# A change to a kernel

A Trainium2 kernel in raw Bass. Each change is traced through the code before it is run; then its result is given, and at the end why.

## The inputs

From the reference program:

~~~python
D_MODEL = 1024
BATCH = 1
SEQ = 512
DEPTH = 1
D_G = D_MODEL // 4
N_GROUPS = 5
D_MIX = N_GROUPS * D_G
N_SUB = 4
HEAD_DIM = D_G // N_SUB
CONV_A = 3
CONV_D = 31
CHUNK = 128
POOL_WINDOWS = (2, 4, 8, 16)
MEM_LEN = 256
LN_EPS = 1e-5
DEEPNORM_ALPHA = (2.0 * DEPTH) ** 0.25
DEEPNORM_BETA = (8.0 * DEPTH) ** -0.25
SPLIT_SIZES = (D_G, D_G, D_G, D_G, D_G, D_G, D_G, D_G, D_G, D_MIX)
D_IN = sum(SPLIT_SIZES)
SPLIT_OFFSETS = tuple(int(o) for o in np.cumsum(SPLIT_SIZES)[:-1])
DEPTH_2 = 2
N_MIXERS = 2
N_MLSTM = (DEPTH_2 + 1) // 2
N_HGRN = DEPTH_2 // 2
CHUNK_2 = 64
M_HEADS = 8
M_DV = D_MODEL // M_HEADS
M_DQK = M_DV // 2
M_QK = M_HEADS * M_DQK
M_V = M_HEADS * M_DV
M_PROJ = 2 * M_QK + 2 * M_V + 2 * M_HEADS
CONV_K = 4
IGATE_CAP = 15.0
HG_EXPAND = 128
HG_HEADS = D_MODEL // HG_EXPAND
HG_DK = HG_EXPAND
HG_DV = D_MODEL // HG_HEADS
HG_PROJ = 2 * HG_HEADS * HG_DK + 2 * D_MODEL
D_FF = 2816
N_EXPERTS = 8
TOP_K = 2
D_FF_EXPERT = D_FF // 2
EPS = 1e-6
NEG = -1e30
def setup_inputs(seed=0):
    out = dict(first_inputs(seed))
    for name, value in second_inputs(seed + 1).items():
        if name != "x":
            out[name + "_2"] = value
    return out
def setup_inputs(seed=0):
    import zlib
    import numpy as np
    out = dict(_drawn_inputs(seed))
    spreads = {}
    factors = {'mem': 3.363,
     'sg_ln_g': 8.0,
     'sg_ln_b': 8.0,
     'sg_b': 4.582,
     'pool_scale': 3.612,
     'cc_dw_b': 8.0,
     'cc_ln_g': 6.406,
     'cc_ln_b': 6.761,
     'w_kv': 3.581,
     'norm1_w_2': 5.624,
     'norm2_w_2': 3.582,
     'final_norm_w_2': 8.894,
     'm_i_bias_2': 8.0,
     'm_conv_b_2': 55.938,
     'm_norm_w_2': 8.0,
     'h_norm_w_2': 8.0}
    for name, (base, spread) in spreads.items():
        noise = np.random.default_rng([zlib.crc32(name.encode()), seed]).standard_normal(out[name].shape)
        drawn = base * np.exp(spread * noise) if base else spread * noise
        out[name] = __import__('jax').numpy.asarray(drawn.astype(out[name].dtype))
    for name, factor in factors.items():
        out[name] = (out[name] * factor).astype(out[name].dtype)
    return out
~~~

## The kernel

This version passes the check below. Parts that the changes do not touch are left out, as marked.

~~~python
from contextlib import ExitStack
import concourse.bass as bass
from concourse import mybir
F32 = mybir.dt.float32
U32 = mybir.dt.uint32
ALU = mybir.AluOpType
ACT = mybir.ActivationFunctionType
AX = mybir.AxisListType.X
P = 128
S = 512
ST = S // P
D = 1024
KD = D // P
DG = 256
MEM = 256
TAPS_A, TAPS_D, TAPS_M = 3, 31, 4
HEADS = 8
# ... lines 18 to 20 left out
KE = FFE // P
EXPERTS = 8
ALPHA = 2.0 ** 0.25
SLOTS = 8
SLOT = 11 * P
BANKS = 4
# ... lines 27 to 30 left out
CAPS = (CAP, 192, 160, 160, 144, 128, 128, 128)
FIRST = tuple(sum(CAPS[:r]) for r in range(EXPERTS))
# ... lines 33 to 43 left out
def columns(table):
    at, out = 0, {}
# ... lines 46 to 51 left out
class Link:
    def __init__(self, sem):
        self.sem, self.n = sem, 0
    def on(self, eng):
        def step(ins):
            self.n += 1
            ins.then_inc(self.sem, 1)
            eng.wait_ge(self.sem, self.n)
            return ins
        return step
class Stream:
    def __init__(self):
        self.uses, self.last, self.done = [0] * SLOTS, [0] * SLOTS, 0
    def place(self, n, kt, dram, order=None):
        plan = Plan()
        plan.order = order or list(range(n))
        plan.n, plan.kt, plan.dram = n, kt, dram
        plan.done = self.done
        plan.uses = list(self.uses)
        plan.free = list(self.last)
# ... lines 72 to 78 left out
def rows(i, n):
    return slice(i * n, (i + 1) * n)
class Chip:
    def __init__(self, nc, ctx):
        self.nc, self.ctx = nc, ctx
        sb = self.sb
        self.X = sb("x_res", [P, KD, S])
        self.HN = sb("x_norm", [P, KD, S])
        self.A = sb("act", [P, 32, S])
        self.W = sb("work", [P, 18, S])
        self.ring = sb("ring", [P, SLOTS, SLOT])
        self.par = sb("par", [P, NPAR])
        self.cst = sb("cst", [P, NCST])
        self.ones128 = sb("ones128", [P, P])
        self.ones256 = sb("ones256", [P, P])
        self.ones1024 = sb("ones1024", [P, P])
        self.ones = sb("ones", [P, P])
        self.lvl = sb("lvl", [P, 8, P], U32)
        self.sel = sb("sel", [HEADS, HEADS, P])
        self.sgw = sb("sgw", [P, 4, P])
        self.sgb = sb("sgb", [P, 2, P])
# ... lines 100 to 105 stand in the diff
        self.small = sb("small", [P, 64])
        self.table = sb("table", [P, 3 * ST + GATHERS + 1 + EXPERTS], U32)
        self.rank_caps = sb("rank_caps", [P, EXPERTS])
        self.rank_first = sb("rank_first", [P, EXPERTS])
        self.zero = sb("zero", [EXPERTS, PASSES * ROWS // EXPERTS], U32)
        self.w12 = sb("w12", [P, 2 * ST])
        dram = lambda n, shape, dt=F32: nc.dram_tensor(n, shape, dt, kind="Internal").ap()
        self.d_tokens = dram("tokens_of_expert", (PASSES * ROWS, 1), U32)
        self.d_rows = dram("normed_rows", (S, D))
        self.d_result = dram("expert_rows", (PASSES * ROWS, D))
        self.ps = ctx.enter_context(nc.psum_tensor("banks", [P, 8, S], F32))
        self.loaded = [self.sem(f"slot{s}_loaded") for s in range(SLOTS)]
        self.blocks_done = self.sem("blocks_done")
        self.evac = self.sem("blocks_out")
        self.vlink, self.alink, self.glink, self.plink = (Link(self.sem(n)) for n in
                                                          ("dve_step", "act_step", "pool_step", "pe_step"))
        self.norm_in, self.norm_mean, self.norm_cent, self.norm_sq, self.norm_var, self.norm_std = (
            self.sem(n) for n in ("norm_in", "norm_mean", "norm_centred", "norm_squared", "norm_var", "norm_std"))
        self.norms = self.means = self.waited = 0
        self.rms_sq, self.rms_sum, self.rms_stat, self.rms_std, self.rms_inv, self.rms_spread, self.rms_half, \
            self.hn_ready = (self.sem(n) for n in (
# ... lines 127 to 129 left out
        self.stored = self.sem("stored")
    def sb(self, name, shape, dt=F32):
        return self.ctx.enter_context(self.nc.sbuf_tensor("sb_" + name, shape, dt))
    def sem(self, name):
        return self.ctx.enter_context(self.nc.semaphore(name))
    def p(self, name, i=None, n=1):
        a, b = PCOL[name]
        return self.par[:, a:b] if i is None else self.par[:, a + i:a + i + n]
    def c(self, name):
        a, b = CCOL[name]
        return self.cst[:, a:b]
def load_first(m, sp, plan):
    w = plan.kt * P
    for s in range(min(SLOTS, plan.n)):
        if plan.free[s]:
            sp.wait_ge(m.blocks_done, plan.free[s])
        sp.dma_start(m.ring[:, s, 0:w], plan.dram[plan.order[s]]).then_inc(m.loaded[s], 16)
def load_rest(m, sp, plan):
# ... lines 148 to 163 left out
def product(m, pe, plan, block, loop=True, after=None, first=None):
    def one(b, s, use, block=block):
# ... lines 166 to 183 left out
def by_features(m, act, kt, ready=None):
# ... lines 185 to 192 left out
def by_tokens(m, act, kt, tiles):
# ... lines 194 to 200 left out
class Norm:
    def __init__(self, m, v, ones, sq, std, eps, centred, waits=True, bank=4):
# ... lines 203 to 205 left out
        self.k, self.mean_k, self.in_k = m.norms, centred and m.means, waits and m.waited
        self.v, self.ones, self.sq, self.std, self.eps, self.bank = v, ones, sq, std, eps, bank
        self.n = v.shape[1]
    def pe(self, m, pe):
        bank, nt = m.ps[:, self.bank, :], self.n
# ... lines 211 to 217 left out
        bank = m.ps[:, self.bank + 1, :]
# ... lines 219 to 221 left out
    def act(self, m, act):
        self.square(m, act)
        self.root(m, act)
    def square(self, m, act):
        if self.mean_k:
            act.wait_ge(m.norm_cent, self.mean_k)
        elif self.in_k:
            act.wait_ge(m.norm_in, self.in_k)
        m.nc.scalar.activation(self.sq, self.v, ACT.Square).then_inc(m.norm_sq, 1)
    def root(self, m, act):
        act.wait_ge(m.norm_var, self.k)
        m.nc.scalar.activation(self.std, m.ps[:, self.bank + 1, :], ACT.Sqrt, bias=self.eps).then_inc(m.norm_std, 1)
    def dve(self, m, dve):
        if self.mean_k:
            dve.wait_ge(m.norm_mean, self.mean_k)
            mean = m.ps[:, self.bank, :].unsqueeze(1).broadcast_to([P, self.n, S])
            m.nc.vector.tensor_tensor(self.v, self.v, mean, ALU.subtract).then_inc(m.norm_cent, 1)
        dve.wait_ge(m.norm_std, self.k)
        m.vlink.on(dve)(m.nc.vector.reciprocal(self.std, self.std))
    def spread(self, n=None):
        return self.std.unsqueeze(1).broadcast_to([P, n or self.n, S])
# ... lines 243 to 246 left out
        self.scale, self.shift = scale_of(m, layer, half), shift_of(m, layer, half)
        self.sq = m.W[:, 8:10, :]
        self.acc = m.W[:, 10, :]
        self.std, self.inv = m.small[:, 40:40 + ST], m.small[:, 44:44 + ST]
    def square(self, m, act, k, x, bias=0.0):
        if k >= 2:
            act.wait_ge(m.rms_sum, self.sums + k - 1)
        m.nc.scalar.activation(self.acc if k == 0 else self.sq[:, k % 2, :], x, ACT.Square,
                               bias=bias).then_inc(m.rms_sq, 1)
    def add(self, m, pool, k):
        pool.wait_ge(m.rms_sq, self.base + k + 1)
        if k:
            pool.wait_ge(m.rms_sum, self.sums + k)
            m.nc.gpsimd.tensor_tensor(self.acc, self.acc, self.sq[:, k % 2, :], ALU.add).then_inc(m.rms_sum, 1)
        else:
            pool.sem_inc(m.rms_sum, 1)
    def stat(self, m, pe, parts):
        for n, (part, sem, count) in enumerate(parts):
# ... lines 265 to 269 left out
    def stat_of_sums(self, m, pe):
        self.stat(m, pe, [(self.acc, m.rms_sum, self.sums + KD - 1),
                          (self.sq[:, (KD - 1) % 2, :], m.rms_sq, self.base + KD)])
    def root(self, m, act):
        act.wait_ge(m.rms_stat, self.i)
        m.nc.scalar.activation(self.std, m.ps[:, 6, 0:ST], ACT.Sqrt, bias=m.c("eps6")).then_inc(m.rms_std, 1)
    def invert(self, m, dve):
        dve.wait_ge(m.rms_std, self.i)
        m.nc.vector.reciprocal(self.inv, self.std).then_inc(m.rms_inv, 1)
    def spread(self, m, pe):
        pe.wait_ge(m.rms_inv, self.i)
        for t in range(ST):
            last = m.nc.tensor.matmul(m.ps[:, 7, rows(t, P)], self.inv[:, t:t + 1].broadcast_to([P, P]), m.c("ident"),
                                      start=True, stop=True)
        last.then_inc(m.rms_spread, 1)
    def scale_tiles(self, m, dve):
        dve.wait_ge(m.rms_spread, self.i)
        for k in range(KD):
            m.nc.vector.scalar_tensor_tensor(m.HN[:, k, :], m.X[:, k, :], self.scale(k), m.ps[:, 7, :], ALU.mult,
                                             ALU.mult).then_inc(m.rms_half, 1)
    def shift_tiles(self, m, act):
        for k in range(KD):
            act.wait_ge(m.rms_half, self.base + k + 1)
            m.nc.scalar.activation(m.HN[:, k, :], m.HN[:, k, :], ACT.Identity,
                                   bias=self.shift(k)).then_inc(m.hn_ready, 1)
    def need(self, m, pe):
        return lambda k: pe.wait_ge(m.hn_ready, self.base + k + 1)
def give(eng, ins, sem, count):
    ins.then_inc(sem, 1)
    eng.wait_ge(sem, count)
DA, DGT, XC, XA, BA, CA, V, U, Q, GATE = 0, 2, 4, 6, 8, 10, 12, 14, 16, 18
# ... lines 301 to 309 left out
        def _(sp):
            sp.dma_start(m.memT, a["memT"]).then_inc(m.s_mem, 16)
            load_first(m, sp, m.plans["kv"])
            sp.dma_start(m.X[:], a["xT"]).then_inc(m.s_x, 16)
# ... lines 314 to 330 left out
        def _(dve):
            step = m.vlink.on(dve)
            for t, v in ((m.ones128, 1 / P), (m.ones256, 1 / DG), (m.ones1024, 1 / D), (m.ones, 1.0)):
                step(nc.vector.memset(t[:], v))
# ... lines 335 to 350 left out
def stage_project(m):
    nc, A, W = m.nc, m.A, m.W
# ... lines 353 to 358 left out
    m.conv = W[:, 10:12, :]
    with nc.Block() as block:
        @block.sync
        def _(sp):
            load_first(m, sp, inn)
            load_rest(m, sp, inn)
            load_first(m, sp, out)
        @block.tensor
        def _(pe):
            pe.wait_ge(m.s_mem, 16)
            keys, values = by_features(m, m.memT, KD), by_tokens(m, m.memT, KD, 2)
            turn = iter((keys, keys, values, values))
# ... lines 371 to 383 left out
        def _(pool):
            for n in range(2 * 6 * KD * D // COND):
                if n >= CHUNKS:
                    pool.wait_ge(chunk_used, n - CHUNKS + 1)
                pool.dma_start(chunk[n % CHUNKS], m.cond_w[n]).then_inc(chunk_in[n % CHUNKS], 16)
        @block.scalar
        def _(act):
# ... lines 391 to 399 left out
            for b in range(inn.n):
                act.wait_ge(m.blocks_done, inn.done + b + 1)
                how = (ACT.Sigmoid if DGT <= b < XC else ACT.Gelu_apprx_tanh if V <= b < Q else
# ... lines 403 to 405 left out
        def _(dve):
# ... lines 407 to 421 left out
            def take(c):
                n = COND // P
                step(nc.vector.tensor_tensor(m.mod[:, rows(c, n)], m.ps[:, 4 + c % 2, 0:n],
                                             m.p("ada_b")[:, rows(c, n)], ALU.add))
# ... lines 426 to 471 left out
            for layer in range(2):
                for half, w in ((0, "norm1"), (1, "norm2")):
                    at = layer * 48 + half * 24 + 8
# ... lines 475 to 477 left out
def stage_mix(m):
    nc, A, W, ps = m.nc, m.A, m.W, m.ps
# ... lines 480 to 482 left out
    sq, std, pooled = A[:, XC:XC + 2, :], A[:, XA, :], W[:, 12:14, :]
    prob = A[:, 2:4, :].rearrange("p a (b c) -> p (a b) c", c=MEM)
    prT = A[:, 0:2, :]
    norm_v = Norm(m, v, m.ones256[:], sq, std, m.c("eps5"), True, waits=False)
    norm_c = Norm(m, m.conv, m.ones256[:], sq, std, m.c("eps5"), True, waits=False)
    mx, nmx, rs, ri = (m.small[:, rows(i, 4)] for i in range(4))
    (vn_ready, vt_ready, vt_out, mixed, mixed_used, conv_ready, conv_act, pw_done, pool_done, score, score_top, probs,
     probs_scaled, pt_ready, pt_out, pv_done, masked, y_out) = (m.sem("mix_" + n) for n in (
         "v_normed", "v_turned", "v_turned_out", "gating", "gating_used", "conv_normed", "conv_silu", "pointwise",
         "pooled", "scores", "score_max", "exp", "probs", "probs_turned", "probs_turned_out", "attended", "masked",
         "attended_out"))
    with nc.Block() as block:
        @block.gpsimd
        def _(pool):
# ... lines 497 to 502 stand in the diff
            norm_c.pe(m, pe)
            pe.wait_ge(vn_ready, 1)
            for c in range(ST):
                for f in range(2):
                    last = nc.tensor.transpose(ps[:, 6 + c // 2, (c % 2) * DG + f * P:(c % 2) * DG + f * P + P],
                                               v[:, f, rows(c, P)], m.c("ident"))
            last.then_inc(vt_ready, 1)
            pe.wait_ge(vt_out, 1)
            pe.wait_ge(masked, 4)
            for h in range(4):
                lo = 64 * (h % 2)
# ... lines 514 to 526 left out
            for h in range(4):
                lo = 64 * (h % 2)
                pe.wait_ge(mixed_used, 1 + 0 * h)
                if h:
                    pe.wait_ge(probs, h)
# ... lines 532 to 548 left out
        def _(act):
# ... lines 550 to 555 left out
            for f in range(2):
                last = nc.scalar.activation(m.conv[:, f, :], m.conv[:, f, :], ACT.Silu, bias=m.p("cc_b", f),
                                            scale=m.p("cc_g", f))
# ... lines 559 to 561 left out
            for h in range(4):
                act.wait_ge(score_top, h + 1)
                for t in range(ST):
                    last = nc.scalar.activation(prob[:, t, :], ps[:, t // 2, rows(t % 2, MEM)], ACT.Exp,
                                                bias=nmx[:, t:t + 1], scale=0.125, accum_out=rs[:, t:t + 1])
# ... lines 567 to 613 left out
def stage_out(m):
    nc, X, ps = m.nc, m.X, m.ps
    plan = m.plans["out"]
    rms = m.norm_after["out"]
    total, sq = m.W[:, 12, :], m.W[:, 13:15, :]
    std, inv = m.small[:, 48:48 + ST], m.small[:, 52:52 + ST]
    summed, mean, centred, squared, stat, rooted, inverse, spread, scaled, shifted = (m.sem("ln_" + n) for n in (
        "summed", "mean", "centred", "squared", "stat", "std", "inverse", "spread", "scaled", "shifted"))
    with nc.Block() as block:
        @block.sync
        def _(sp):
            load_rest(m, sp, plan)
            load_first(m, sp, m.plans["m_in"])
# ... lines 627 to 662 left out
        def _(dve):
            for b in range(plan.n):
                dve.wait_ge(m.blocks_done, plan.done + b + 1)
                nc.vector.scalar_tensor_tensor(X[:, b, :], X[:, b, :], ALPHA, ps[:, b % BANKS, :], ALU.mult,
                                               ALU.add).then_inc(m.evac, 1)
            dve.wait_ge(mean, 1)
            for k in range(KD):
                nc.vector.tensor_tensor(X[:, k, :], X[:, k, :], ps[:, 4, :], ALU.subtract).then_inc(centred, 1)
            dve.wait_ge(rooted, 1)
            nc.vector.reciprocal(inv, std).then_inc(inverse, 1)
            dve.wait_ge(spread, 1)
# ... lines 674 to 679 left out
        def _(act):
            nc.scalar.preload_act_table(ACT.Sqrt)
            for k in range(KD):
# ... lines 683 to 685 left out
                nc.scalar.activation(sq[:, k % 2, :], X[:, k, :], ACT.Square).then_inc(squared, 1)
            act.wait_ge(stat, KD)
            nc.scalar.activation(std, ps[:, 5, 0:ST], ACT.Sqrt, bias=m.c("eps5")).then_inc(rooted, 1)
            for k in range(KD):
                act.wait_ge(scaled, k + 1)
                rms.square(m, act, k, X[:, k, :], m.p("ln_b", k))
            rms.root(m, act)
def shift_of(m, layer, half):
    return lambda i: m.mod[:, layer * 48 + half * 24 + i:layer * 48 + half * 24 + i + 1]
def scale_of(m, layer, half):
# ... lines 696 to 761 stand in the diff
            one = W[0:HEADS, 12, :]
            step(nc.vector.memset(one, 1.0))
            step(nc.vector.tensor_tensor_scan(out=g["m"], data0=one, data1=g["t"], initial=0.0, op0=ALU.mult,
                                              op1=ALU.add))
            give(dve, nc.vector.scalar_tensor_tensor(g["i"], g["i"], 15.0, g["m"], ALU.mult, ALU.subtract),
# ... lines 767 to 876 stand in the diff
    with nc.Block() as block:
        @block.sync
        def _(sp):
            load_rest(m, sp, plan)
            if nxt:
                load_first(m, sp, m.plans[nxt])
        @block.tensor
        def _(pe):
            parts = [by_features(m, act_in[:, h * kt:(h + 1) * kt, :], kt) for h in range(halves)]
            turn = iter(parts * plan.n)
            product(m, pe, plan, lambda bank, w: next(turn)(bank, w))
            norm.stat_of_sums(m, pe)
            norm.spread(m, pe)
        @block.vector
        def _(dve):
            for b in range(plan.n):
                dve.wait_ge(m.blocks_done, plan.done + b + 1)
                x = m.X[:, b // halves, :]
                nc.vector.scalar_tensor_tensor(x, m.ps[:, b % BANKS, :], gate(b // halves), x, ALU.mult,
                                               ALU.add).then_inc(m.evac, 1)
                if halves > 1:
                    dve.wait_ge(m.evac, plan.done + b + 1)
            norm.invert(m, dve)
        @block.scalar
        def _(act):
            nc.scalar.preload_act_table(ACT.Sqrt)
            for k in range(KD):
                act.wait_ge(m.evac, plan.done + (k + 1) * halves)
                norm.square(m, act, k, m.X[:, k, :])
            norm.root(m, act)
        @block.gpsimd
        def _(pool):
            for k in range(KD - 1):
                norm.add(m, pool, k)
def stage_ffn(m):
    nc, A, W, ps = m.nc, m.A, m.W, m.ps
    plan = m.plans["ffn_up"]
    norm = m.norm_after["m_out"]
    silu, = (m.sem("ffn_silu"),)
    pairs = SLOTS // 2
    with nc.Block() as block:
        @block.sync
        def _(sp):
            load_rest(m, sp, plan)
            load_first(m, sp, m.plans["ffn_down"])
        @block.tensor
        def _(pe):
            product(m, pe, plan, by_features(m, m.HN, KD), first=by_features(m, m.HN, KD, norm.need(m, pe)))
        turns, rest = divmod(plan.n // 2, pairs)
        @block.scalar
        def _(act):
            norm.shift_tiles(m, act)
            def one(j, s):
                act.wait_ge(m.blocks_done, j * 2 + (plan.done + 1))
                out = j * 2 + (plan.done - 2)
                act.wait_ge(m.evac, out)
                nc.scalar.activation(W[:, s % 2, :], ps[:, 2 * s % BANKS, :], ACT.Silu).then_inc(silu, 1)
# ... lines 934 to 939 left out
        def _(dve):
            norm.scale_tiles(m, dve)
            def one(j, s):
                dve.wait_ge(silu, j + 1)
                dve.wait_ge(m.blocks_done, j * 2 + (plan.done + 2))
                out = A[:, bass.ds(j, 1), :] if not isinstance(j, int) else A[:, j:j + 1, :]
                nc.vector.tensor_tensor(out, W[:, s % 2:s % 2 + 1, :], ps[:, (2 * s + 1) % BANKS:(2 * s + 1) % BANKS + 1, :],
                                        ALU.mult).then_inc(m.evac, 2)
# ... lines 948 to 950 left out
            for s in range(rest):
                one(turns * pairs + s, s)
LEVELS = 8
LN_EDGE = 2.0 ** -60
F_FLOOR = 1e-30
CROSS = [(0, 1), (2, 3), (1, 2), (1, 3), (0, 2), (0, 3)]
# ... lines 957 to 963 stand in the diff
    norm = m.norm_after["ffn_down"]
    at = {name: b for b, name in enumerate(H_BLOCKS)}
    out_of = lambda kind, h: plan.done + at[kind, h] + 1
    lb, oml, ex = m.small[:, 16:24], m.small[:, 24:32], m.small[:, 32:40]
    lb_in, lb_exp, both, log_in, log_out, b_ready = (m.sem("h_" + n) for n in (
        "lb_in", "lb_exp", "sigmoids", "log_in", "logs", "sums"))
    t_ready, e_ready, q_ready, k_ready, level_done, level_out, edge_in, cross_in, cross_done, cross_out, \
        head_done = (m.sem("hh_" + n) for n in (
            "diff", "decay", "q", "k", "level", "level_out", "edge_decay", "cross_in", "cross", "cross_out", "head"))
# ... lines 973 to 976 left out
    H = A[:, 24:32, :]
# ... lines 978 to 980 left out
    norms = [Norm(m, A[:, h:h + 1, :], m.ones128[:], H[:, 6:7, :], H[:, 7, :], m.c("eps6"), False, bank=6)
             for h in range(HEADS)]
    VALUES, BETWEEN, NORMED = 3, 5, 6
    with nc.Block() as block:
        @block.sync
        def _(sp):
            load_rest(m, sp, plan)
            load_first(m, sp, m.plans["h_out"])
        @block.tensor
        def _(pe):
            by_feature, by_token = by_features(m, m.HN, KD), by_tokens(m, m.HN, KD, ST)
            def project(kind, h):
                b = at[kind, h]
                s = b % SLOTS
                pe.wait_ge(m.loaded[s], 16 * (plan.uses[s] + b // SLOTS + 1))
# ... lines 996 to 999 left out
            def values(h):
# ... lines 1001 to 1003 left out
                for t in range(ST):
                    parts = [(t, atts[h % 2][:, t, :])] + [(s, cross[:, i, :]) for i, (s, tt) in enumerate(CROSS)
# ... lines 1006 to 1047 left out
        def _(act):
            step = m.alink.on(act)
            def take(kind, h):
                act.wait_ge(m.blocks_done, out_of(kind, h))
                bank = ps[:, at[kind, h] % 2, :]
# ... lines 1053 to 1055 left out
                else:
                    to = {"q": q_of, "v": v_of, "g": g_of}[kind](h)
# ... lines 1058 to 1069 left out
            def edges(h):
                b = b_of(h)
                step(nc.scalar.activation(eq[:, P:], b[:, P:], ACT.Exp))
                for t in range(ST - 1):
                    last = nc.scalar.activation(ek[:, rows(t, P)], b[:, rows(t, P)], ACT.Exp, scale=-1.0,
                                                bias=b[:, (t + 1) * P - 1:(t + 1) * P])
# ... lines 1076 to 1166 left out
            def take(h, j):
                n = h * LEVELS + j
                dve.wait_ge(level_done, n + 1)
                give(dve, nc.vector.copy_predicated(atts[h % 2], m.lvl[:, j:j + 1, :].broadcast_to([P, ST, P]),
                                                    tile4(ps[:, 2 + n % 2, :])), level_out, n + 1)
# ... lines 1172 to 1234 left out
    nc, A, W, ps = m.nc, m.A, m.W, m.ps
    norm = m.norm_after["h_out"]
# ... lines 1237 to 1247 left out
    top1, top2, at, slot1, slot2 = (col(i) for i in range(5))
# ... lines 1249 to 1252 left out
    scored, exp_in, exp_out, chosen, placed, tables, scattered, row_ready, row_out, row_stored = (
        m.sem("r_" + n) for n in ("logits", "exp_in", "exp", "chosen", "ranks", "tables", "scattered", "row_turned",
                                  "row_out", "row_stored"))
# ... lines 1256 to 1276 left out
                    nc.tensor.matmul(ps[:, 5, rows(t, EXPERTS)], m.c("before") if s == t else m.ones[:],
                                     both[:, s, :], start=(s == 0), stop=(s == t))
# ... lines 1279 to 1356 left out
    nc, A, W, ps = m.nc, m.A, m.W, m.ps
    up, down = 2 * KE, KD
    total = up + down
    done = m.stream.done
    used = [len(range(s, total, SLOTS)) for s in range(SLOTS)]
    uses = list(m.stream.uses)
# ... lines 1363 to 1377 left out
    need = [-(-(FIRST[r] + CAPS[r]) // P) for r in range(EXPERTS)]
# ... lines 1379 to 1540 left out
    nc, A, W, ps = m.nc, m.A, m.W, m.ps
# ... lines 1542 to 1574 left out
        def _(pe):
            for t in range(ST):
                pe.wait_ge(mixed, t + 1)
                for k in range(KD):
                    last = nc.tensor.transpose(ps[:, k, rows(t, P)], row(2 * t)[:, rows(k, P)], m.c("ident"))
            last.then_inc(turned, 1)
def stage_final(m, a):
    nc = m.nc
    norm = Norm(m, m.X[:], m.ones1024[:], m.W[:, 0:8, :], m.W[:, 8, :], m.c("eps6"), False, waits=False)
    ready = m.sem("out_ready")
    with nc.Block() as block:
        @block.tensor
        def _(pe):
            norm.pe(m, pe)
        @block.scalar
        def _(act):
            norm.act(m, act)
        @block.vector
        def _(dve):
            norm.dve(m, dve)
            for i in range(KD):
                nc.vector.scalar_tensor_tensor(m.HN[:, i, :], m.X[:, i, :], m.p("final", i), norm.std, ALU.mult,
                                               ALU.mult).then_inc(ready, 1)
        @block.sync
        def _(sp):
            for i in range(KD):
                sp.wait_ge(ready, i + 1)
                sp.dma_start(a["out"][:, i, :], m.HN[:, i, :]).then_inc(m.stored, 16)
            sp.wait_ge(m.stored, 16 * KD)
def program(nc, a):
    with ExitStack() as ctx:
        m = Chip(nc, ctx)
        m.stream, m.cond_w = Stream(), a["cond_w"]
        stream = m.stream
        m.plans = {name: stream.place(n, kt, a["w_" + name], ORDERS.get(name)) for name, n, kt in STREAM
                   if "w_" + name in a}
        m.norm_after = {name: TokenNorm(m, *which) for name, which in (
            ("out", (0, 0)), ("m_out", (0, 1)), ("ffn_down", (1, 0)), ("h_out", (1, 1)))}
        stage_setup(m, a)
# ... lines 1614 to 1622 stand in the diff
        stage_residual(m, "h_out", m.A[:, 0:8, :], KD, gate_of(m, 1, 0), None)
        stage_route(m)
        stage_experts(m, a)
        stage_combine(m)
        stage_final(m, a)
def by_tile(np, v):
# ... lines 1629 to 1632 left out
def lay_out(np, i):
# ... lines 1634 to 1664 left out
    m_in, up = i["m_w_in_2"][0], 2 * HEADS
    out["gw"] = tiles(m_in[:, -up:])
# ... lines 1667 to 1695 left out
~~~

## The check

Each version is built for the chip and then run in the instruction-level simulator with its race detector on. The run must end, and the outputs must be finite and agree with the reference within bounds. A version can fail by a data race, a semaphore race, a deadlock, NaN or inf, wrong values, a read of memory that it has not written, or a refusal by the build. The simulator fills memory that was never written with NaN and refuses most reads of bytes that still belong to an earlier tile. The race detector takes semaphore waits and drains, with what follows from them, as order. Queue order serves between TensorE's matmuls and transposes, except in the row-tile case below; on another engine it does not order a compute instruction's write after an earlier compute instruction's read, whatever the distance. It also counts as data races, when nothing orders them, two engines on one PSUM bank and 32-partition quadrant, reads included; two matmuls from different row tiles of one tiling mode into one bank and quadrant; and two Pool instructions in which different Q7 cores both read or both write the same 16 partitions, the cores being counted from each operand's start partition. A wait on an engine's compute instruction covers its earlier compute instructions. Most reads of SBUF or PSUM bytes last written under another tensor's name are refused, padding included.

## Change 1, to the kernel above

~~~diff
--- before.py
+++ after.py
@@ -100,6 +100,7 @@
         self.plw = sb("plw", [P, 2, P])
         self.pw = sb("pw", [P, 2, DG])
         self.gw = sb("gw", [P, KD, 16])
+        self.gates_w = sb("gates_w", [P, KD, 32 + HEADS])
         self.rw = sb("rw", [P, KD, EXPERTS])
         self.mod = sb("mod", [P, 96])
         self.cond = sb("cond", [P, KD])
@@ -497,6 +498,10 @@
             for h in range(4):
                 last = nc.gpsimd.tensor_tensor(m.sgw[:, h, :], m.sgw[:, h, :], m.c("tri"), ALU.mult)
                 give(pool, last, masked, h + 1)
+            step = m.glink.on(pool)
+            step(nc.gpsimd.memset(m.gates_w[:], 0.0))
+            for j in range(2):
+                step(nc.gpsimd.tensor_copy(m.gates_w[:, :, 32 * j:32 * j + HEADS], m.gw[:, :, rows(j, HEADS)]))
         @block.tensor
         def _(pe):
             norm_v.pe(m, pe)
@@ -696,66 +701,228 @@
     return lambda i: m.mod[:, layer * 48 + half * 24 + 8 + i:layer * 48 + half * 24 + 9 + i]
 def gate_of(m, layer, half):
     return lambda i: m.mod[:, layer * 48 + half * 24 + 16 + i:layer * 48 + half * 24 + 17 + i]
-def stage_m_project(m):
+M_FIRST = [("q", 0), ("k", 0), ("v", 0), ("o", 0)]
+M_BESIDE = [[("v", 1), ("q", 1)], [("k", 1), ("o", 1), ("v", 2)], [("o", 2), ("v", 3), ("q", 2)],
+            [("k", 2), ("o", 3), ("v", 4)], [("o", 4), ("v", 5), ("q", 3)], [("k", 3), ("o", 5), ("v", 6)],
+            [("o", 6), ("v", 7)], [("o", 7)]]
+M_BLOCKS = M_FIRST + [block for beside in M_BESIDE for block in beside]
+def out_piece(m, pe, plan, act_in, b, ks, kt=KD):
+    s = b % SLOTS
+    if ks[0] == 0:
+        pe.wait_ge(m.loaded[s], 16 * (plan.uses[s] + b // SLOTS + 1))
+    for k in ks:
+        last = m.nc.tensor.matmul(m.ps[:, b % BANKS, :], m.ring[:, s, rows(k, P)], act_in[:, k, :], start=(k == 0),
+                                  stop=(k == kt - 1))
+    if ks[-1] == kt - 1:
+        last.then_inc(m.blocks_done, 1)
+def add_to_residual(m, dve, plan, gate):
+    for b in range(plan.n):
+        dve.wait_ge(m.blocks_done, plan.done + b + 1)
+        m.nc.vector.scalar_tensor_tensor(m.X[:, b, :], m.ps[:, b % BANKS, :], gate(b), m.X[:, b, :], ALU.mult,
+                                         ALU.add).then_inc(m.evac, 1)
+def stage_m(m):
     nc, A, W, ps = m.nc, m.A, m.W, m.ps
-    plan = m.plans["m_in"]
-    norm = m.norm_after["out"]
-    m.g = {n: W[0:HEADS, 17 - j, :] for j, n in enumerate(("i", "f", "t", "m"))}
-    g = m.g
-    m.cT = W[:, 13, 0:ST * HEADS].rearrange("p (t h) -> p t h", h=HEADS)
-    gates, gate_in, gate_soft, f_ready, em_in, conv_in, c_ready, cT_ready = (m.sem("m_" + n) for n in (
-        "gates", "gate_rows", "gate_funcs", "forget", "floor_in", "conv_in", "decay", "decay_turned"))
+    plan, out = m.plans["m_in"], m.plans["m_out"]
+    norm_in, norm_out = m.norm_after["out"], m.norm_after["m_out"]
+    at = {name: b for b, name in enumerate(M_BLOCKS)}
+    out_of = lambda kind, h: plan.done + at[kind, h] + 1
+    g = {n: W[0:HEADS, 17 - j, :] for j, n in enumerate(("i", "f", "t", "m"))}
+    cT = W[:, 13, 0:ST * HEADS].rearrange("p (t h) -> p t h", h=HEADS)
+    prob, den, dec = W[:, 0:4, :], W[:, 4, :], W[:, 6:10, :]
+    values = A[:, 8:16, :]
+    raw = lambda n: A[:, 24 + n % 2, :]
+    convs = [name for name in M_BLOCKS if name[0] in "qk"]
+    qk_tile = lambda kind, j: A[:, j + 4 * (kind == "k"), :]
+    scores = (ps[:, 2, :], ps[:, 3, P:], ps[:, 4, 2 * P:], ps[:, 4, 0:P])
+    gates, gate_in, gate_soft, floor_log, floor_out, conv_in, conv_out, c_ready, cT_ready, cT_out, row_out, spread, \
+        floor, floor_in, edge, decay, score, prob_ready, counted, summed, head_out = (m.sem("m_" + n) for n in (
+            "gates", "gate_rows", "gate_funcs", "floor_log", "floor_exp", "conv_in", "conv_out", "decay_row",
+            "decay_turned", "decay_taken", "max_row", "rows", "floor_spread", "floor_taken", "edge", "decay", "scores",
+            "weights", "weight_sums", "values", "head_out"))
+    norms = [Norm(m, values[:, h:h + 1, :], m.ones128[:], W[:, 5:6, :], W[:, 10, :], m.c("eps6"), False, bank=6)
+             for h in range(HEADS)]
+    EARLY = 6
     with nc.Block() as block:
         @block.sync
         def _(sp):
             load_rest(m, sp, plan)
-            load_first(m, sp, m.plans["m_out"])
+            load_first(m, sp, out)
+            load_rest(m, sp, out)
+            load_first(m, sp, m.plans["ffn_up"])
         @block.tensor
         def _(pe):
-            need = norm.need(m, pe)
-            for j in range(2):
-                for k in range(KD):
-                    if j == 0:
-                        need(k)
-                    last = nc.tensor.matmul(ps[0:HEADS, 4 + j, :], m.gw[:, k, rows(j, HEADS)], m.HN[:, k, :],
-                                            start=(k == 0), stop=(k == KD - 1))
+            by_feature, by_token = by_features(m, m.HN, KD), by_tokens(m, m.HN, KD, ST)
+            def project(kind, h):
+                b = at[kind, h]
+                s = b % SLOTS
+                pe.wait_ge(m.loaded[s], 16 * (plan.uses[s] + b // SLOTS + 1))
+                if b >= 2:
+                    pe.wait_ge(m.evac, plan.done + b - 1)
+                (by_token if kind == "v" else by_feature)(ps[:, b % 2, :], m.ring[:, s, :]).then_inc(m.blocks_done, 1)
+            def totals(h):
+                pe.wait_ge(prob_ready, h + 1)
+                pe.wait_ge(m.evac, out_of("v", h))
+                pe.wait_ge(floor_in, h + 1)
+                if h:
+                    pe.wait_ge(m.norm_std, norms[h - 1].k)
+                for bank in (6, 7):
+                    for i in range(ST):
+                        last = nc.tensor.matmul(ps[:, bank, i * P:],
+                                                values[:, h, rows(i, P)] if bank == 7 else m.ones[:],
+                                                prob[:, i, i * P:], start=(i == 0), stop=(i == ST - 1))
+                    last.then_inc(counted if bank == 6 else summed, 1)
+            def spread_floor(h):
+                if h:
+                    pe.wait_ge(m.norm_in, norms[h - 1].in_k)
+                else:
+                    pe.wait_ge(cT_out, 1)
+                    pe.wait_ge(floor_out, 1)
+                nc.tensor.matmul(ps[:, 6, :], m.sel[:, h, :], g["f"], start=True, stop=True).then_inc(floor, 1)
+            need = norm_in.need(m, pe)
+            for k in range(KD):
+                need(k)
+                last = nc.tensor.matmul(ps[0:32 + HEADS, 4, :], m.gates_w[:, k, :], m.HN[:, k, :], start=(k == 0),
+                                        stop=(k == KD - 1))
             last.then_inc(gates, 1)
-            parts = by_features(m, m.HN, KD), by_tokens(m, m.HN, KD, ST)
-            turn = iter([parts[0]] * 8 + [parts[1]] * 8 + [parts[0]] * 8)
-            product(m, pe, plan, lambda bank, w: next(turn)(bank, w), loop=False)
+            for kind, h in M_FIRST[0:3]:
+                project(kind, h)
             pe.wait_ge(c_ready, 1)
             for t in range(ST):
                 last = nc.tensor.transpose(ps[:, 6, rows(t, HEADS)], g["i"][:, rows(t, P)],
                                            m.c("ident")[0:HEADS, 0:HEADS])
             last.then_inc(cT_ready, 1)
+            project(*M_FIRST[3])
+            for h in range(HEADS):
+                lo = 64 * (h % 2)
+                if h:
+                    pe.wait_ge(prob_ready, h)
+                else:
+                    pe.wait_ge(row_out, 1)
+                nc.tensor.matmul(ps[:, 5, :], m.sel[:, h, :], g["t"], start=True, stop=True).then_inc(spread, 1)
+                pe.wait_ge(conv_out, 2 * (h // 2 + 1))
+                for i in range(ST):
+                    last = nc.tensor.matmul(scores[i], qk_tile("k", h // 2)[lo:lo + 64, rows(i, P)],
+                                            qk_tile("q", h // 2)[lo:lo + 64, i * P:], start=True, stop=True)
+                last.then_inc(score, 1)
+                project(*M_BESIDE[h][0])
+                if h:
+                    totals(h - 1)
+                for name in M_BESIDE[h][1:]:
+                    project(*name)
+                if h == HEADS - 1:
+                    pe.wait_ge(head_out, EARLY)
+                    pe.wait_ge(m.evac, plan.done + plan.n - 1)
+                    out_piece(m, pe, out, values, 0, range(0, EARLY))
+                spread_floor(h)
+                if h:
+                    norms[h - 1].pe(m, pe)
+            totals(HEADS - 1)
+            pe.wait_ge(m.evac, plan.done + plan.n)
+            out_piece(m, pe, out, values, 1, range(0, EARLY))
+            out_piece(m, pe, out, values, 2, range(0, EARLY))
+            norms[HEADS - 1].pe(m, pe)
+            out_piece(m, pe, out, values, 3, range(0, EARLY))
+            for b in range(4):
+                for k in range(EARLY, HEADS):
+                    pe.wait_ge(head_out, k + 1)
+                    out_piece(m, pe, out, values, b, (k,))
+            for b in range(4, out.n):
+                pe.wait_ge(m.evac, out.done + b - BANKS + 1)
+                out_piece(m, pe, out, values, b, range(KD))
+            norm_out.stat_of_sums(m, pe)
+            norm_out.spread(m, pe)
         @block.scalar
         def _(act):
             step = m.alink.on(act)
-            norm.shift_tiles(m, act)
+            def take(kind, h):
+                act.wait_ge(m.blocks_done, out_of(kind, h))
+                bank = ps[:, at[kind, h] % 2, :]
+                to = (A[:, 16 + h, :] if kind == "o" else values[:, h, :] if kind == "v" else
+                      raw(convs.index((kind, h))))
+                nc.scalar.activation(to, bank, ACT.Sigmoid if kind == "o" else ACT.Copy).then_inc(m.evac, 1)
+            def conv_silu(kind, j):
+                n = convs.index((kind, j))
+                act.wait_ge(conv_in, n + 1)
+                x = qk_tile(kind, j)
+                give(act, nc.scalar.activation(x, x, ACT.Silu, bias=m.p("m_conv_b", j + 4 * (kind == "k"))), conv_out,
+                     n + 1)
+            norm_in.shift_tiles(m, act)
             act.wait_ge(gate_in, 1)
             step(nc.scalar.activation(g["i"], g["i"], ACT.Tanh, scale=1 / 15.0))
             step(nc.scalar.activation(g["t"], g["t"], ACT.Exp, scale=-1.0))
             give(act, nc.scalar.activation(g["t"], g["t"], ACT.Ln, bias=m.c("one")[0:HEADS, :]), gate_soft, 1)
-            for b in range(plan.n):
-                act.wait_ge(m.blocks_done, plan.done + b + 1)
-                how = ACT.Sigmoid if b >= 16 else ACT.Copy
-                nc.scalar.activation(A[:, b, :], ps[:, b % BANKS, :], how).then_inc(m.evac, 1)
-                if b == 9:
-                    act.wait_ge(conv_in, 1)
-                if 9 <= b < 16:
-                    act.wait_ge(conv_in, b - 8)
-                    step(nc.scalar.activation(A[:, b - 9, :], A[:, b - 9, :], ACT.Silu, bias=m.p("m_conv_b", b - 9)))
-            act.wait_ge(conv_in, 8)
-            step(nc.scalar.activation(A[:, 7, :], A[:, 7, :], ACT.Silu, bias=m.p("m_conv_b", 7)))
-            act.wait_ge(em_in, 1)
-            step(nc.scalar.activation(g["f"], g["m"], ACT.Exp, scale=-1.0))
+            take("q", 0)
+            take("k", 0)
+            conv_silu("q", 0)
+            act.wait_ge(floor_log, 1)
+            give(act, nc.scalar.activation(g["f"], g["m"], ACT.Exp, scale=-1.0), floor_out, 1)
+            take("v", 0)
+            conv_silu("k", 0)
+            take("o", 0)
+            for h in range(HEADS):
+                act.wait_ge(edge, h + 1)
+                for i in range(ST):
+                    c = cT[:, i, h:h + 1]
+                    last = nc.scalar.activation(dec[:, i, rows(i, P)], dec[:, i, rows(i, P)], ACT.Exp, bias=c)
+                    if i < ST - 1:
+                        step(last)
+                        step(nc.scalar.activation(dec[:, i, (i + 1) * P:], ps[:, 5, (i + 1) * P:], ACT.Exp, bias=c))
+                give(act, last, decay, h + 1)
+                if h and M_BESIDE[h - 1][-1][0] == "q":
+                    conv_silu(*M_BESIDE[h - 1][-1])
+                for name in M_BESIDE[h][0:2]:
+                    take(*name)
+                if h:
+                    norms[h - 1].square(m, act)
+                for name in M_BESIDE[h][2:]:
+                    take(*name)
+                if M_BESIDE[h][0][0] == "k":
+                    conv_silu(*M_BESIDE[h][0])
+                if h:
+                    norms[h - 1].root(m, act)
+            norms[HEADS - 1].act(m, act)
+            for k in range(KD):
+                act.wait_ge(m.evac, out.done + k + 1)
+                norm_out.square(m, act, k, m.X[:, k, :])
+            norm_out.root(m, act)
+        @block.gpsimd
+        def _(pool):
+            for k in range(KD - 1):
+                norm_out.add(m, pool, k)
         @block.vector
         def _(dve):
             step = m.vlink.on(dve)
-            norm.scale_tiles(m, dve)
+            def conv(kind, j):
+                n, b = convs.index((kind, j)), j + 4 * (kind == "k")
+                dve.wait_ge(m.evac, out_of(kind, j))
+                x, y = raw(n), qk_tile(kind, j)
+                step(nc.vector.tensor_scalar(y, x, m.p("m_conv_w", 8 * (TAPS_M - 1) + b), None, ALU.mult))
+                for back in range(1, TAPS_M):
+                    last = nc.vector.scalar_tensor_tensor(y[:, back:], x[:, :S - back],
+                                                          m.p("m_conv_w", 8 * (TAPS_M - 1 - back) + b), y[:, back:],
+                                                          ALU.mult, ALU.add)
+                    if back < TAPS_M - 1:
+                        step(last)
+                give(dve, last, conv_in, n + 1)
+            def divide(h):
+                dve.wait_ge(counted, h + 1)
+                step(nc.vector.scalar_tensor_tensor(den, ps[:, 6, :], -1.0, den, ALU.mult, ALU.max))
+                step(nc.vector.tensor_tensor(den, den, ps[:, 6, :], ALU.max))
+                step(nc.vector.reciprocal(den, den))
+                dve.wait_ge(summed, h + 1)
+                give(dve, nc.vector.tensor_tensor(values[:, h, :], ps[:, 7, :], den, ALU.mult), m.norm_in,
+                     norms[h].in_k)
+            def finish(h):
+                y = values[:, h, :]
+                norms[h].dve(m, dve)
+                step(nc.vector.scalar_tensor_tensor(y, y, m.p("m_norm", h), norms[h].std, ALU.mult, ALU.mult))
+                dve.wait_ge(m.evac, out_of("o", h))
+                give(dve, nc.vector.tensor_tensor(y, y, A[:, 16 + h, :], ALU.mult), head_out, h + 1)
+            norm_in.scale_tiles(m, dve)
             dve.wait_ge(gates, 1)
             step(nc.vector.tensor_scalar(g["i"], ps[0:HEADS, 4, :], m.p("mi_b")[0:HEADS, :], None, ALU.add))
-            step(nc.vector.tensor_scalar(g["f"], ps[0:HEADS, 5, :], m.p("mf_b")[0:HEADS, :], None, ALU.add))
+            step(nc.vector.tensor_copy(g["f"], ps[32:32 + HEADS, 4, :]))
+            step(nc.vector.tensor_scalar(g["f"], g["f"], m.p("mf_b")[0:HEADS, :], None, ALU.add))
             give(dve, nc.vector.scalar_tensor_tensor(g["t"], g["f"], -1.0, g["f"], ALU.mult, ALU.max), gate_in, 1)
             dve.wait_ge(gate_soft, 1)
             step(nc.vector.scalar_tensor_tensor(g["t"], g["f"], 0.0, g["t"], ALU.min, ALU.subtract))
@@ -767,110 +934,42 @@
                  c_ready, 1)
             step(nc.vector.tensor_tensor_scan(out=g["t"], data0=one, data1=g["i"], initial=0.0, op0=ALU.mult,
                                               op1=ALU.max))
-            give(dve, nc.vector.tensor_tensor(g["m"], g["m"], g["t"], ALU.add), em_in, 1)
-            step(nc.vector.tensor_scalar(g["t"], g["t"], -1.0, None, ALU.mult))
-            for b in range(8):
-                dve.wait_ge(m.evac, plan.done + b + 1)
-                x, y = W[:, b % 2, :], A[:, b, :]
-                step(nc.vector.tensor_copy(x, y))
-                step(nc.vector.tensor_scalar(y, x, m.p("m_conv_w", 8 * (TAPS_M - 1) + b), None, ALU.mult))
-                for back in range(1, TAPS_M):
-                    last = nc.vector.scalar_tensor_tensor(y[:, back:], x[:, :S - back],
-                                                          m.p("m_conv_w", 8 * (TAPS_M - 1 - back) + b), y[:, back:],
-                                                          ALU.mult, ALU.add)
-                    if back < TAPS_M - 1:
-                        step(last)
-                give(dve, last, conv_in, b + 1)
+            give(dve, nc.vector.tensor_tensor(g["m"], g["m"], g["t"], ALU.add), floor_log, 1)
+            give(dve, nc.vector.tensor_scalar(g["t"], g["t"], -1.0, None, ALU.mult), row_out, 1)
+            conv("q", 0)
+            conv("k", 0)
             dve.wait_ge(cT_ready, 1)
-            step(nc.vector.tensor_copy(m.cT, ps[:, 6, 0:ST * HEADS].rearrange("p (t h) -> p t h", h=HEADS)))
-def stage_m_heads(m):
-    nc, A, W, ps, g = m.nc, m.A, m.W, m.ps, m.g
-    prob, dens, sq = W[:, 0:4, :], (W[:, 4, :], W[:, 11, :]), W[:, 5:6, :]
-    dec = W[:, 6:10, :]
-    spread, edge, decay, score, prob_ready, counted, summed = (m.sem("mh_" + n) for n in (
-        "rows", "edge", "decay", "scores", "weights", "weight_sums", "values"))
-    norms = [Norm(m, A[:, 8 + h:9 + h, :], m.ones128[:], sq, W[:, 10, :], m.c("eps6"), False, bank=4)
-             for h in range(HEADS)]
-    def totals(pe, h):
-        pe.wait_ge(prob_ready, h + 1)
-        if h:
-            pe.wait_ge(m.norm_std, norms[h - 1].k)
-        for bank in (6, 5):
-            for i in range(ST):
-                last = nc.tensor.matmul(ps[:, bank, i * P:], A[:, 8 + h, rows(i, P)] if bank == 5 else m.ones[:],
-                                        prob[:, i, i * P:], start=(i == 0), stop=(i == ST - 1))
-            last.then_inc(counted if bank == 6 else summed, 1)
-    with nc.Block() as block:
-        @block.tensor
-        def _(pe):
-            for h in range(HEADS):
-                lo = 64 * (h % 2)
-                if h:
-                    pe.wait_ge(prob_ready, h)
-                nc.tensor.matmul(ps[:, 4, :], m.sel[:, h, :], g["t"], start=True, stop=True)
-                nc.tensor.matmul(ps[:, 7, :], m.sel[:, h, :], g["f"], start=True, stop=True).then_inc(spread, 1)
-                for i in range(ST):
-                    last = nc.tensor.matmul(ps[:, i, i * P:], A[lo:lo + 64, 4 + h // 2, rows(i, P)],
-                                            A[lo:lo + 64, h // 2, i * P:], start=True, stop=True)
-                last.then_inc(score, 1)
-                if h:
-                    totals(pe, h - 1)
-                    norms[h - 1].pe(m, pe)
-            totals(pe, HEADS - 1)
-            norms[HEADS - 1].pe(m, pe)
-        @block.scalar
-        def _(act):
-            step = m.alink.on(act)
-            for h in range(HEADS):
-                act.wait_ge(edge, h + 1)
-                for i in range(ST):
-                    c = m.cT[:, i, h:h + 1]
-                    last = nc.scalar.activation(dec[:, i, rows(i, P)], dec[:, i, rows(i, P)], ACT.Exp, bias=c)
-                    if i < ST - 1:
-                        step(last)
-                        step(nc.scalar.activation(dec[:, i, (i + 1) * P:], ps[:, 4, (i + 1) * P:], ACT.Exp, bias=c))
-                give(act, last, decay, h + 1)
-                if h:
-                    norms[h - 1].act(m, act)
-            norms[HEADS - 1].act(m, act)
-        @block.vector
-        def _(dve):
-            step = m.vlink.on(dve)
-            def divide(h):
-                y, den = A[:, 8 + h, :], dens[h % 2]
-                dve.wait_ge(counted, h + 1)
-                step(nc.vector.scalar_tensor_tensor(den, ps[:, 6, :], -1.0, den, ALU.mult, ALU.max))
-                step(nc.vector.tensor_tensor(den, den, ps[:, 6, :], ALU.max))
-                step(nc.vector.reciprocal(den, den))
-                dve.wait_ge(summed, h + 1)
-                give(dve, nc.vector.tensor_tensor(y, ps[:, 5, :], den, ALU.mult), m.norm_in, norms[h].in_k)
-            def finish(h):
-                y = A[:, 8 + h, :]
-                norms[h].dve(m, dve)
-                step(nc.vector.scalar_tensor_tensor(y, y, m.p("m_norm", h), norms[h].std, ALU.mult, ALU.mult))
-                step(nc.vector.tensor_tensor(y, y, A[:, 16 + h, :], ALU.mult))
+            give(dve, nc.vector.tensor_copy(cT, ps[:, 6, 0:ST * HEADS].rearrange("p (t h) -> p t h", h=HEADS)),
+                 cT_out, 1)
             for h in range(HEADS):
                 dve.wait_ge(spread, h + 1)
-                step(nc.vector.tensor_copy(dens[h % 2], ps[:, 7, :]))
                 for i in range(ST):
-                    last = nc.vector.tensor_tensor(dec[:, i, rows(i, P)], ps[:, 4, rows(i, P)], m.c("neg"), ALU.add)
+                    last = nc.vector.tensor_tensor(dec[:, i, rows(i, P)], ps[:, 5, rows(i, P)], m.c("neg"), ALU.add)
                     if i < ST - 1:
                         step(last)
                 give(dve, last, edge, h + 1)
-                if h:
-                    divide(h - 1)
+                if h >= 2:
+                    finish(h - 2)
                 dve.wait_ge(decay, h + 1)
                 dve.wait_ge(score, h + 1)
                 for i in range(ST):
-                    last = nc.vector.scalar_tensor_tensor(prob[:, i, i * P:], ps[:, i, i * P:], 0.125,
-                                                          dec[:, i, i * P:], ALU.mult, ALU.mult)
+                    last = nc.vector.scalar_tensor_tensor(prob[:, i, i * P:], scores[i], 0.125, dec[:, i, i * P:],
+                                                          ALU.mult, ALU.mult)
                     if i < ST - 1:
                         step(last)
                 give(dve, last, prob_ready, h + 1)
                 if h:
-                    finish(h - 1)
+                    divide(h - 1)
+                for name in M_BESIDE[h]:
+                    if name[0] in "qk":
+                        conv(*name)
+                dve.wait_ge(floor, h + 1)
+                give(dve, nc.vector.tensor_copy(den, ps[:, 6, :]), floor_in, h + 1)
+            finish(HEADS - 2)
             divide(HEADS - 1)
             finish(HEADS - 1)
+            add_to_residual(m, dve, out, gate_of(m, 0, 0))
+            norm_out.invert(m, dve)
 def stage_residual(m, name, act_in, kt, gate, nxt, halves=1):
     nc, plan = m.nc, m.plans[name]
     norm = m.norm_after[name]
@@ -957,7 +1056,8 @@
 H_BESIDE = [{j: block for j, block in ((0, ("q", h + 1)), (2, ("g", h)), (4, ("f", h + 2)), (6, ("v", h + 1)))
              if block[1] < HEADS} for h in range(HEADS)]
 H_BLOCKS = [("f", 0), ("q", 0), ("f", 1), ("v", 0)] + [beside[j] for beside in H_BESIDE for j in sorted(beside)]
-ORDERS = {"h_in": ["qfvg".index(kind) * HEADS + h for kind, h in H_BLOCKS]}
+ORDERS = {"h_in": ["qfvg".index(kind) * HEADS + h for kind, h in H_BLOCKS],
+          "m_in": [{"q": 0, "k": 4, "v": 8, "o": 16}[kind] + h for kind, h in M_BLOCKS]}
 def stage_h(m):
     nc, A, W, ps = m.nc, m.A, m.W, m.ps
     plan = m.plans["h_in"]
@@ -1614,9 +1714,7 @@
         stage_project(m)
         stage_mix(m)
         stage_out(m)
-        stage_m_project(m)
-        stage_m_heads(m)
-        stage_residual(m, "m_out", m.A[:, 8:16, :], KD, gate_of(m, 0, 0), "ffn_up")
+        stage_m(m)
         stage_ffn(m)
         stage_residual(m, "ffn_down", m.A, KE, gate_of(m, 0, 1), "h_in", halves=2)
         stage_h(m)
~~~

### Trace

1. Hunks in order.
 - Chip: new SBUF tensor `gates_w` [128, 8, 40], 1280 B per partition.
 - `stage_mix`, Pool: memset of `gates_w`, then two copies out of `m.gw`, through `glink`.
 - Helpers `out_piece` and `add_to_residual`, and the lists `M_FIRST`, `M_BESIDE`, `M_BLOCKS`.
 - `stage_m` replaces `stage_m_project`, `stage_m_heads` and the `m_out` call of `stage_residual`. Projections use banks 0 and 1; scores use banks 2, 3, 4; the row spread uses bank 5; floor and counts use bank 6; values and variance use bank 7. W holds `prob` 0-3, `den` 4, squares 5, `dec` 6-9, `std` 10.
 - `ORDERS` gains `m_in`; `program` calls `stage_m`.

2. `gates_w`: the memset covers all 40 columns, and `step` waits on it. The copies fill columns 0-7 and 32-39 from `m.gw` columns 0-7 and 8-15. PE reads it a stage later. The load of `m.gw` and its wait are in left-out lines. All Pool operands start at partition 0 and cover 128 partitions, so each core keeps its own 16. The space total cannot be formed, because NPAR and NCST are left out.

3. Gate matmul: `ps[0:32 + HEADS, 4, :]` has 40 output partitions and 512 fp32 columns, which is one bank. The forget rows land at partitions 32-39. `tensor_copy(g["f"], ps[32:32 + HEADS, 4, :])` has one PSUM input and an SBUF output at partition 0. The Trainium skill has VectorE reading PSUM legally, and its rule about two inputs starting in different quadrants concerns SBUF inputs, so this copy is outside it. The following add is in place and separated by `step`. Closed.

4. Block list: 4 + 2 + 3 + 3 + 3 + 3 + 3 + 2 + 1 = 24 names, with q 0-3, k 0-3, v 0-7 and o 0-7 once each. The `ORDERS` bases 0, 4, 8, 16 fit the old sequence of 8 q/k, 8 v and 8 o blocks. `take` on ACT runs q0, k0, v0, o0, then `M_BESIDE[h][0:2]` and `[2:]`, which is block order, so `m.evac` counts blocks.
 `project` for b = 4 waits `plan.done + 3`, so bank 0's block 2 is out. For b = 23 it waits `plan.done + 22`, so block 21 in bank 1 is out. Closed.

5. `raw(n)` has two buffers. May `take` overwrite one that DVE still reads? q1 is n = 2 and reuses the tile of q0; `conv_silu("q", 0)` has already waited `conv_in` 1. k1 is n = 3; `conv_silu("k", 0)` waited `conv_in` 2. The last, k3, is n = 7; k2's silu at h = 3 waited `conv_in` 6. Closed.

6. Bank 5 and `dec`. PE rewrites bank 5 for h = 1 after `prob_ready` 1. DVE gave that after `decay` 1, which ACT gave after its bank-5 reads. `dec` is rewritten by DVE only after its own `give(..., prob_ready, h + 1)`, and by ACT after `edge`. Closed.

7. `prob = W[:, 0:4, :]` is a single buffer. May DVE write head h's weights while PE still reads head h-1's? PE at h = 1 runs:
 `pe.wait_ge(prob_ready, 1)`, the row spread, the score matmuls with `last.then_inc(score, 1)` (score reaches 2), `project("k", 1)`, and only then `totals(0)`. `totals(0)` streams `prob[:, i, i * P:]` as the moving operand for banks 6 and 7.
 DVE at h = 1 runs: `spread` 2, the edge adds, no `finish` since h < 2, then
 `dve.wait_ge(decay, h + 1)` and `dve.wait_ge(score, h + 1)`, both for 2, then four writes to `prob[:, i, i * P:]`. Only afterwards comes `divide(h - 1)`, which waits `counted` 1 and `summed` 1.

8. Each DVE wait before that write is tested for cover. `spread` 2 and `score` 2 come from PE instructions ahead of `totals(0)`, so they cover nothing after them. `decay` 2 comes from ACT after `edge` 2, and the ACT instructions before it wait on nothing that follows `totals(0)`: at h = 0 it took v1 and q1. `floor` 1, waited at the end of DVE's h = 0, comes from `spread_floor(0)`, which PE issues before h = 1. So no wait orders `totals(0)`'s reads of `prob` before DVE's writes for head 1.
 In the removed code `divide(h - 1)` stood before the `prob` write, and its waits on `counted` and `summed` made that order. The move took those waits behind the write, and no second `prob` buffer was added.

9. Does a later head repair it? At h = 2, `finish(0)` waits `norm_std` for head 0 only, while `totals(1)` is after `score` 3 and `project("o", 2)`. At h = 7, `finish(5)` concerns head 5, and `totals(6)` follows `score` 8. The gap is at every h from 1 to 7. In practice PE runs a whole projection between the score increment and `totals`, so the writes can really arrive first and spoil the sums; the detector needs only the missing order.

10. The remaining banks. Bank 6: `spread_floor(h)` waits `norm_in` of head h-1, after `divide` read banks 6 and 7. `totals(h)` waits `floor_in`, so the floor was copied to `den`. The copy into `den` at h follows `divide(h - 1)` on DVE, whose last `give` waits. Bank 7: `totals(h)` waits `norm_std` of head h-1, after ACT read the variance. Closed.

11. Early output pieces: block 0 goes to bank 0 after `plan.done + 23` blocks are evacuated, leaving only o7 in bank 1; block 1 waits for 24. Banks 2 and 3 are used after `totals(7)`, which waited `prob_ready` 8. Completions then come in order b = 0 to 7, since `blocks_done` is raised only when `ks[-1]` is 7. `norm_out` reuses W 8-10 after DVE's `evac`, so after `finish(7)`. Closed.

12. Deadlock: PE at h = 7 waits `head_out` 6, given by `finish(5)` on DVE at h = 7, ahead of `divide(6)`; it needs `root(5)` on ACT at h = 6, whose `norms[5].pe` ran in PE's h = 6. `floor` 8 follows `divide(6)`. No cycle shows.

13. Weighing: one fault stands, the unordered PE read and DVE write of `prob`, first at head 1 and on every schedule in terms of missing order. Wrong sums may follow from it, but the detector should report the pair first. The unseen wait on `m.gw` and the SBUF total remain minor doubts. The forecast is a data race in SBUF on W columns 0-3.

Verdict before the run: it fails with a data race (chance of passing: 4 in 100).

### Result

The version failed with a data race.

~~~text
RaceCondition: Single-core race (core 0)
WRITE(sb_work) without proper synchronization with prior op READ(sb_work) which is PE instruction #748, but this WRITE is only synchronized with PE instructions through #735.
Prior Instruction I-2420 :  PE Matmult out=[dt.float32@banks_set+3584:[[4096, 128], [1, 512]]] in=[dt.float32@sb_work_set:[[9216, 128], [1, 512]], dt.float32@sb_act_set+4096:[[16384, 128], [1, 128]]] start_tensor_calc=True stop_tensor_calc=False tile_size=(128, 128) tile_position=(0, 0) 
Current Instruction I-3392 : DVE TensorScalarPtr wait:S[m_scores]>=2 out=[dt.float32@sb_work_set:[[9216, 128], [1, 512]]] in=[dt.float32@banks_set+1024:[[4096, 128], [1, 512]], 0.125, dt.float32@sb_work_set+3072:[[9216, 128], [1, 512]]] op0=AluOpType.mult reverse0=False op1=AluOpType.mult reverse1=False apply_transpose=False is_tensor_scalar_addr=False is_scalar_tensor_tensor=True is_tensor_tensor_scan=False negate_second_output=False  update:S[dve_step]++1
~~~

## Trying a fix

Steps 7 and 8 found it: PE #748 is `totals(0)` streaming `prob` into bank 7; the DVE write waits `m_scores` 2, covered only through PE #735. Waiting on `summed` before the write supplies the order and leaves `divide` where the change put it.

~~~diff
--- before.py
+++ after.py
@@ -953,4 +953,6 @@
                 dve.wait_ge(decay, h + 1)
                 dve.wait_ge(score, h + 1)
+                if h:
+                    dve.wait_ge(summed, h)
                 for i in range(ST):
                     last = nc.vector.scalar_tensor_tensor(prob[:, i, i * P:], scores[i], 0.125, dec[:, i, i * P:],
~~~

`summed` h is raised by the last matmul of `totals(h - 1)`, so every read of `prob` for both banks precedes the new weights. The new risk is a cycle, but `totals(h - 1)` needs only `prob_ready` h, `floor_in` h, evacuated values and `norm_std` of head h-2, all given before this wait. Counts are unchanged. What remains is a second fault hidden behind the first, perhaps in left-out lines or the SBUF total; the printed banks and tiles appear ordered. Chance of passing: 87 in 100.

The patched version passed the check.

The run confirms that the wait on `summed` orders `totals(h - 1)` before the next weights; the patched version was not run on a chip. It cures the fault. It gives up overlapping those sums with the next weight write, which a second `prob` buffer would keep, but leaves `divide` late. "needs only" is too narrow: `totals(h - 1)` also queues behind `project(*M_BESIDE[h][0])`, with its `loaded` and `m.evac` waits.

## Why change 1 failed

The deciding rule is the check's: semaphore waits order engines, and a wait covers only the awaited instruction and what is ordered before it. Before the change, the waits on `counted` and `summed` inside `divide(h - 1)` stood ahead of the weight write.

A chip would be exposed too: the Trainium skill's architecture page calls unsynchronised access to one memory by parallel engines a real hazard. How often it strikes was not run.

The trace in hindsight. The forecast was right, and by the real cause; steps 7 and 8 decided it, and they hold. Step 2's "a stage later" is one short, since `stage_out` stands between `stage_mix` and `stage_m`. Recounted: 4 + 20 = 24 blocks, `project` waiting `plan.done + 3` at b = 4 and `plan.done + 22` at b = 23, and the gap at h = 1 to 7.

Step 2 left the wait for `m.gw` and the space total to left-out lines; the patched version keeps the same `gates_w` lines and passed, so both doubts are settled for the build and simulator. Its pass also supports the closings in steps 10 to 12. Step 9's claim that the writes can arrive first in practice is argued from the code, not run.

To carry over. When a reordering moves a consumer's completion waits behind the next write to a single buffer, check whether any remaining wait covers the previous reader. If none does, wait on that reader before the write, or add a second buffer and check that its older reader is already awaited.
